# A change to a kernel

A Trainium2 kernel in raw Bass. Each change is traced through the code before it is run; then its result is given, and at the end why.

## The inputs

From the reference program:

~~~python
D_MODEL = 1024
BATCH = 1
SEQ = 512
DEPTH = 2
CTX_LEN = 256
GRID_W = 64
Q_BLOCK = 128
ROPE_THETA = 10000.0
EPS = 1e-6
F_GROUPS = 4
F_GROUP_DIM = 128
F_WIDTH = F_GROUPS * F_GROUP_DIM
MLA_HEADS = 8
MLA_Q_RANK = 256
MLA_KV_RANK = 256
MLA_NOPE_DIM = 64
MLA_ROPE_DIM = 32
MLA_QK_DIM = MLA_NOPE_DIM + MLA_ROPE_DIM
MLA_V_DIM = 64
MLA_WIDTH = MLA_HEADS * MLA_V_DIM
GQA_HEADS = 8
GQA_KV_HEADS = 2
GQA_GROUP = GQA_HEADS // GQA_KV_HEADS
GQA_HEAD_DIM = 64
GQA_WIDTH = GQA_HEADS * GQA_HEAD_DIM
GQA_KV_WIDTH = GQA_KV_HEADS * GQA_HEAD_DIM
N_BRANCHES = 3
D_FF = 4 * D_MODEL
N_MOD = 6
KV_COLS = MLA_KV_RANK + MLA_ROPE_DIM + 2 * GQA_KV_WIDTH
KV_SPLITS = (MLA_KV_RANK, MLA_KV_RANK + MLA_ROPE_DIM, MLA_KV_RANK + MLA_ROPE_DIM + GQA_KV_WIDTH)
REST_SPLITS = (F_WIDTH, F_WIDTH + MLA_Q_RANK, F_WIDTH + MLA_Q_RANK + GQA_WIDTH)
IN_COLS = KV_COLS + F_WIDTH + MLA_Q_RANK + GQA_WIDTH + N_BRANCHES * D_MODEL
HEAD_DIM = 64
N_A_LAYERS = DEPTH // 2
MEM_HEADS = 4
def setup_inputs(seed=0):
    out = dict(first_inputs(seed))
    for name, value in second_inputs(seed + 1).items():
        if name != "x":
            out[name + "_2"] = value
    return out
def setup_inputs(seed=0):
    import zlib
    import numpy as np
    out = dict(_drawn_inputs(seed))
    spreads = {}
    factors = {'ctx': 7.273,
     'b_ada': 4.072,
     'b_gate': 8.0,
     'mla_q_g': 8.0,
     'mla_kv_g': 8.0,
     'w_uq': 6.29,
     'w_uk': 6.879,
     'gqa_q_g': 8.0,
     'gqa_k_g': 8.0,
     'a_norm_2': 3.991,
     'a_q_norm_2': 8.0,
     'a_k_norm_2': 7.757,
     'a_lambda_q1_2': 3.689,
     'a_subln_2': 7.095,
     'kv_norm_2': 8.0,
     'b_norm_2': 8.0,
     'mem_norm_2': 8.0,
     'mem_q_norm_2': 8.0,
     'mem_k_norm_2': 8.0}
    for name, (base, spread) in spreads.items():
        noise = np.random.default_rng([zlib.crc32(name.encode()), seed]).standard_normal(out[name].shape)
        drawn = base * np.exp(spread * noise) if base else spread * noise
        out[name] = __import__('jax').numpy.asarray(drawn.astype(out[name].dtype))
    for name, factor in factors.items():
        out[name] = (out[name] * factor).astype(out[name].dtype)
    return out
~~~

## The kernel

This version passes the check below. Parts that the changes do not touch are left out, as marked.

~~~python
from collections import namedtuple
from contextlib import ExitStack, contextmanager
import itertools
from math import sqrt
import numpy as np
import concourse.bass as bass
from concourse import mybir
F32 = mybir.dt.float32
F32R = mybir.dt.float32r
I32 = mybir.dt.int32
ALU = mybir.AluOpType
ACT = mybir.ActivationFunctionType
AX_X = mybir.AxisListType.X
ds = bass.ds
P = 128
D = 1024
KD = D // P
S, M = 512, 256
T = S + M
XT, CT, NT = S // P, M // P, T // P
DEPTH = 2
# ... lines 22 to 52 left out
        self.sem, self.n = sem, 0
class Chain:
    def __init__(self, sem):
        self.sem, self.base, self.k = sem, 0, 0
    def link(self, eng, ins):
        self.k += 1
        ins.then_inc(self.sem, 1)
        eng.wait_ge(self.sem, self.base + self.k)
# ... lines 61 to 78 left out
def build(nc, A, out):
    ctx = ExitStack()
    with ctx:
        def sb(name, *shape, dt=F32):
            return ctx.enter_context(nc.sbuf_tensor(name, [P, *shape], dt))
# ... lines 84 to 89 left out
        def signal(name):
            return Signal(ctx.enter_context(nc.semaphore(name)))
# ... lines 92 to 97 left out
        HT = placed("HT", KD, T)
        ring = [placed(f"ring{s}", SLOT) for s in range(SLOTS)]
        U = placed("U", 34128)
        ident = sb("ident", P)
        rope = sb("rope", XT, 96)
        modc = sb("modc", DEPTH, 6 * KD, 2)
# ... lines 104 to 119 left out
        MIX = view(0, KD, T)
# ... lines 121 to 133 left out
        ps = ctx.enter_context(nc.psum_tensor("ps", [P, 8, 512], F32))
# ... lines 135 to 138 left out
        HT_LO = rounded_view("ht_lo", "HT", 0, KD, T)
# ... lines 140 to 146 left out
        tile_stored = [signal(f"tile_stored{i}") for i in range(2)]
        xn_ready = signal("xn_ready")
        scores_ready = signal("scores_ready")
        o_done = signal("o_done")
        var_ready = signal("var_ready")
        root_ready = signal("root_ready")
        turn_done = signal("turn_done")
# ... lines 154 to 159 stand in the diff
        scales_ready = signal("scales_ready")
        wo_loaded = signal("wo_loaded")
        g_loaded = signal("g_loaded")
        gb_loaded = signal("gb_loaded")
        gb_scaled = signal("gb_scaled")
        tile_gained = signal("tile_gained")
# ... lines 166 to 214 left out
        act_chain = Chain(ctx.enter_context(nc.semaphore("act_chain")))
# ... lines 216 to 228 left out
        def split_operand(src, hi, lo, n):
            with block() as b:
                @b.scalar
                def _(act):
                    for k in range(KD):
                        act.activation(hi[:, k, 0:n], src[:, k, 0:n], ACT.Copy).then_inc(act_done.sem, 1)
# ... lines 235 to 253 left out
        def gemm(G, mms, evac, depth, split=None, join=True, ready=None, loads=None, macs=None, behind=None, between=None, pieced=None, given=False, beside=None, middle=None):
            n, parts, issue = streams[at_stream[0]]
            at_stream[0] += 1
            with block(join) as b:
# ... lines 258 to 306 left out
                if split:
                    name, cols, hi, pieces, *more = split
                    scale = more[0] if more else (None, None)
                    cols = cols if isinstance(cols, tuple) else (cols, cols)
                    def splitter(eng):
                        def body(i):
                            for s in range(SLOTS):
# ... lines 314 to 319 left out
                                for q in range(pieces):
# ... lines 321 to 331 left out
                                    eng.tensor_tensor(LO[s][:, piece], w, h.bitcast(F32),
                                                      ALU.subtract).then_inc(w_split[s].sem, 1)
# ... lines 334 to 396 left out
        def ada_biases():
            with block(False) as b:
# ... lines 399 to 406 left out
                def _(dve):
                    dve.wait_ge(bias_turned.sem, 1)
                    turned = ps[:, 7, 0:DEPTH * 6 * KD].rearrange("p (l j) -> p l j", l=DEPTH)
# ... lines 410 to 443 left out
        class Macs:
# ... lines 445 to 455 left out
            def store(self, sp, u):
                l, part, half = self.units[u]
# ... lines 458 to 461 left out
            def sp(self, sp, slot_index):
# ... lines 463 to 471 left out
                if u is not None:
                    l, part, half = self.units[u]
# ... lines 474 to 481 left out
            def load(self, sp, u, q):
                l, part, half = self.units[u]
# ... lines 484 to 525 left out
            def take(self, dve, slot_index):
# ... lines 527 to 529 left out
                l, part, half = self.units[u]
                dve.wait_ge(mac_summed.sem, self.base + u + 1)
                if part % 3 == 2:
                    dve.wait_ge(mac_bias.sem, 32 * (self.row_base + self.rows[u + 1]))
                    dve.tensor_tensor(MAC_ROW[0:2, :], ps[0:2, self.bank, :], MAC_ROW[0:2, :], ALU.add).then_inc(mac_taken.sem, 1)
# ... lines 535 to 541 left out
        def small(l, b):
                @b.sync
                def _(sp):
                    with nc.allow_non_contiguous_dma("columns of small parameters"):
                        for part in range(2):
                            sp.dma_start(bgate[:, part, :], A["b_gate"][l].rearrange("(j p) -> p j", p=P)).then_inc(loaded.sem, 16)
# ... lines 548 to 553 left out
        RSTD = stat[:, 44:50]
        SHIFT = stat[:, 122:128]
# ... lines 556 to 562 left out
        ROOT = stat[:, 240:336]
        def inverse_root(dve, v, n):
            r, half = ROOT[:, 0:n], stat[:, 336:336 + n]
            dve_chain.link(dve, dve.reciprocal(r, r))
            dve_chain.link(dve, dve.tensor_tensor(half, r, r, ALU.mult))
            dve_chain.link(dve, dve.tensor_tensor(half, half, v, ALU.mult))
            dve_chain.link(dve, dve.tensor_scalar(half, half, -0.5, 1.5, ALU.mult, ALU.add))
            dve_chain.link(dve, dve.tensor_tensor(v, r, half, ALU.mult))
        Pass = namedtuple("Pass", "xn turned taken hi ht var root")
        def tile_pass(nt, roots):
            p = Pass(xn_ready.n, turn_done.n, turn_taken.n, hi_ready.n, ht_ready.n, var_ready.n, root_ready.n)
            for sg in (xn_ready, turn_done, turn_taken, hi_ready, ht_ready):
# ... lines 575 to 578 left out
        def spread(dve, p, t, eps, j, square=False):
            r, half, v = ROOT[:, t:t + 1], stat[:, 336 + t:337 + t], RSTD[:, t:t + 1]
# ... lines 581 to 589 left out
            dve_chain.link(dve, dve.tensor_scalar(half, r, v, r, ALU.mult, ALU.mult))
            dve_chain.link(dve, dve.tensor_scalar(half, half, -0.5, 1.5, ALU.mult, ALU.add))
            dve_chain.link(dve, dve.tensor_scalar(v, half, r, None, ALU.mult))
# ... lines 593 to 595 left out
        def gain_bias(dve, t):
            x = X[:, t, :]
            dve_chain.link(dve, dve.scalar_tensor_tensor(x, x, MV[:, t, 0:1], GB_ROWS[:, 0, :], ALU.subtract, ALU.mult))
            dve.scalar_tensor_tensor(x, x, RSTD[:, t:t + 1], GB_ROWS[:, 1, :], ALU.mult, ALU.add).then_inc(tile_gained.sem, 1)
            dve.wait_ge(tile_gained.sem, tile_gained.n + t + 1)
        def keep_warm(pe, bank, n):
            for _ in range(n):
                pe.matmul(ps[:, bank, 0:P], ident[:, :], ident[:, :], start=True, stop=True)
        def turn_tile(pe, p, n, xn, bank, warm=0):
            if n >= 2:
                pe.wait_ge(turn_taken.sem, p.taken + n - 1)
            keep_warm(pe, bank, warm)
            pe.wait_ge(xn_ready.sem, p.xn + n + 1)
            for k in range(KD):
                last = pe.transpose(ps[:, bank + k // 4, k % 4 * P:(k % 4 + 1) * P], xn[:, k * P:(k + 1) * P], ident[:, :])
            last.then_inc(turn_done.sem, 1)
        def place_tile(act, p, l, part, t, bank, n=KD):
            who = 0 if t < XT else 1
            tokens = slice(t * P, (t + 1) * P)
            act.wait_ge(turn_done.sem, p.turned + t + 1)
            for k in range(n):
                last = act.activation(HT[:, k, tokens], ps[:, bank + k // 4, k % 4 * P:(k % 4 + 1) * P], ACT.Identity,
                                      scale=modc[:, l, (part + 1) * KD + k, who:who + 1],
                                      bias=modc[:, l, part * KD + k, who:who + 1])
            last.then_inc(turn_taken.sem, 1)
        def round_tile(act, p, t, n=None):
# ... lines 622 to 627 stand in the diff
            for k in range(KD):
                last = act.activation(HT[:, k, tokens], ps[:, bank + k // 4, k % 4 * P:(k % 4 + 1) * P], ACT.Identity,
                                      scale=gains[:, int(t >= XT), k:k + 1])
            last.then_inc(turn_taken.sem, 1)
        def rest_tile(pool, p, t, n=None):
            tokens = slice(t * P, (t + 1) * P)
            pool.wait_ge(hi_ready.sem, p.hi + (t if n is None else n) + 1)
            pool.tensor_tensor(HT_LO[:, :, tokens], HT[:, :, tokens], HT_HI[:, :, tokens].bitcast(F32),
                               ALU.subtract).then_inc(ht_ready.sem, 1)
        def store_hi(sp, p):
            sp.wait_ge(hi_ready.sem, p.hi + NT)
            sp.dma_start(hi_d, HT_HI[:, :, :].bitcast(F32)).then_inc(hi_stored.sem, 16)
# ... lines 640 to 643 left out
        def first_ht():
            p = tile_pass(NT, NT)
            ada_biases()
            with block(False) as b:
                @b.vector
                def _(dve):
                    for t in range(NT):
# ... lines 651 to 655 left out
                        dve.tensor_scalar(XNS[:, t, :], X[:, t, :], MV[:, t, 0:1], RSTD[:, t:t + 1],
                                          ALU.subtract, ALU.mult).then_inc(xn_ready.sem, 1)
                @b.scalar
                def _(act):
                    def copied(c):
                        act.wait_ge(mod_made.sem, c + 1)
                        act.activation(MODROW[:, c * 512:(c + 1) * 512], ps[0:2, 4 + c % 3, :], ACT.Copy).then_inc(mod_copied.sem, 1)
                    copied(0)
                    for t in range(NT):
# ... lines 665 to 667 left out
                        if t == 4:
                            act.wait_ge(ring_full[0].sem, 16)
                            for q in range(4):
                                act.activation(PROJECT_W[0][:, first_piece(q)], ring[0][:, first_piece(q)],
                                               ACT.Copy).then_inc(w_rounded[0].sem, 1)
                    copied(3)
                @b.gpsimd
                def _(pool):
                    for q in range(4):
                        pool.wait_ge(w_rounded[0].sem, q + 1)
                        pool.tensor_tensor(LO[0][:, first_piece(q)], ring[0][:, first_piece(q)],
                                           PROJECT_W[0][:, first_piece(q)].bitcast(F32), ALU.subtract).then_inc(w_split[0].sem, 1)
# ... lines 680 to 699 left out
        def place_half(dve, p, t):
            who = 0 if t < XT else 1
            tokens = slice(t * P, (t + 1) * P)
            dve.wait_ge(mod_ready.sem, 1)
            dve.wait_ge(turn_done.sem, p.turned + t + 1)
# ... lines 705 to 714 left out
        HT_HI = rounded_view("ht_hi", "U", at_ot, KD, T)
        PROJECT_W = [rounded_view(f"project_w_hi{s}", "U", at_xn + D + s * KD * 320, KD * 320) for s in range(SLOTS)]
        def project(nt, width, col, dst, join=True, ready=None, macs=None, given=False, beside=None, more=False):
            def mms(s, g, d):
                tokens = slice(g * P, (g + 1) * P)
                return [(4 + d, width, [p for k in range(KD) for p in parts(HT_HI[:, k, tokens], HT_LO[:, k, tokens],
                                                                           *weight_parts(s, PROJECT_W, width, k, 0, width))])]
            def evac(b, n):
                @b.scalar
                def _(act):
                    def body(i):
                        for s in range(2):
                            for g in range(nt):
                                d = s * nt + g
                                act.wait_ge(mm_done.sem, i * (2 * nt) + mm_done.n + d + 1)
                                act.activation(dst[:, g, ds(i * (2 * width) + col + s * width, width)],
                                               ps[:, 4 + d % 4, 0:width], ACT.Copy).then_inc(evac_done.sem, 1)
# ... lines 732 to 746 left out
        def fourier(nt):
# ... lines 748 to 753 left out
            with block() as b:
# ... lines 755 to 786 left out
                def _(act):
                    def sums(i):
                        t0, n, toks, step, f = groups[i]
                        half = toks // 2
                        for trig in range(2):
# ... lines 792 to 794 left out
                            act.activation(to[:, half + 1:toks], src[:, half - 1:0:-1], ACT.Copy,
                                           scale=(1 - 2 * trig) * sqrt(step)).then_inc(evac_done.sem, 1)
                    def transform(i):
                        t0, n, toks, step, f = groups[i]
                        act.wait_ge(mm_done.sem, mm_done.n + transform_at(i))
                        act.activation(FT[:, f, t0 * P:t0 * P + toks], ps[:, 4 + i % 2, 0:toks],
                                       ACT.Copy).then_inc(evac_done.sem, 1)
# ... lines 802 to 930 left out
        def up(nt, nq):
# ... lines 932 to 942 left out
            with block(False) as b:
# ... lines 944 to 953 left out
                def _(act):
                    for g, (pairs, cols, dst, gain) in enumerate(groups):
# ... lines 956 to 959 left out
                        (act.activation(dst, src, ACT.Copy) if gain is None else
                         act.activation(dst, src, ACT.Copy, scale=gain)).then_inc(evac_done.sem, 1)
# ... lines 962 to 1009 left out
        RX = [P1[:, 2 * i:2 * i + 2, 0:256] for i in range(2)]
        RC = [view(at_pr + 2560 + i * 256, 1, 256) for i in range(2)]
# ... lines 1012 to 1018 left out
        def attend(l, nq):
# ... lines 1020 to 1074 left out
            with block(False) as b:
# ... lines 1076 to 1178 left out
                def _(act):
                    def piece(h, i):
# ... lines 1181 to 1183 left out
                        for what, tiles, at in piece_parts(h, i):
                            c0, c1 = tiles[0] * P, (tiles[-1] + 1) * P
# ... lines 1186 to 1202 left out
                    def inverse_sums(h, part):
                        r = h % 2 * HD
                        ones = slice(HD - r, P - r)
                        bank, rec, n = ((5 + h % 2, RX, S), (7, RC, M))[part]
# ... lines 1207 to 1225 left out
                def _(dve):
                    def piece_rest(h, i):
# ... lines 1228 to 1235 left out
                        for what, tiles, at in piece_parts(h, i):
                            c0, c1 = tiles[0] * P, (tiles[-1] + 1) * P
# ... lines 1238 to 1255 left out
                    def rounded(g):
# ... lines 1257 to 1261 left out
                    def output(h, part):
                        r = h % 2 * HD
                        v, ones = slice(r, r + HD), slice(HD - r, P - r)
                        bank, rec, c0, c1 = ((5 + h % 2, RX, 0, S), (7, RC, S, T))[part]
# ... lines 1266 to 1293 left out
                def _(pool):
                    def rest(g):
# ... lines 1296 to 1301 left out
                        pool.tensor_tensor(PL[g % PB][:, :], PF[g % PB], PH[g % PB][:, :].bitcast(F32),
                                           ALU.subtract).then_inc(p_split.sem, 1)
                    def head_values(h, part):
# ... lines 1305 to 1314 left out
                        else:
                            pool.wait_ge(v_rounded.sem, vr_0 + n + 1)
                            pool.tensor_tensor(VB[p][:, :, cols], src, VA[p][:, :, cols].bitcast(F32),
                                               ALU.subtract).then_inc(v_split.sem, 1)
# ... lines 1319 to 1373 left out
        def gated(l, nq, macs):
# ... lines 1375 to 1421 left out
            def evac(b, n):
                @b.scalar
                def _(act):
# ... lines 1425 to 1432 left out
                    for j in range(KD):
                        act.wait_ge(o_taken.sem, o_taken.n - H2 + 2 * j + 2)
                        act.activation(OT_HI[:, j, 0:nq * P], OT[:, j, 0:nq * P], ACT.Copy).then_inc(ot_rounded.sem, 1)
                        if j == 3:
                            weights(0, slice(4, PIECES))
                    for u in range(n):
                        for g, (br, (c0, c1)) in enumerate(order(u)):
                            act.wait_ge(mm_done.sem, mm_done.n + u * G + g + 1)
                            act.wait_ge(evac_done.sem, evac_done.n + u * G + g)
                            act.activation(SIG[c0 // 512][:, 0:c1 - c0], ps[:, 2 * (g % 3), 0:c1 - c0], ACT.Sigmoid,
                                           bias=bgate[:, 0, ds(u + br * KD, 1)]).then_inc(act_done.sem, 1)
# ... lines 1444 to 1461 left out
                def _(dve):
                    for j in range(KD):
                        dve.wait_ge(ot_rounded.sem, ot_rounded.n + j + 1)
                        dve.tensor_tensor(OT_LO[:, j, 0:nq * P], OT[:, j, 0:nq * P], OT_HI[:, j, 0:nq * P].bitcast(F32),
                                          ALU.subtract).then_inc(ot_split.sem, 1)
                    for u in range(n):
                        begun = set()
                        for g, (br, (c0, c1)) in enumerate(order(u)):
                            dve.wait_ge(act_done.sem, act_done.n + u * G + g + 1)
                            gate, y = SIG[c0 // 512][:, 0:c1 - c0], ps[:, 2 * (g % 3) + 1, 0:c1 - c0]
                            mix = MIX[:, u, c0:c1]
                            if c0 in begun:
                                dve_chain.link(dve, dve.tensor_tensor(gate, gate, y, ALU.mult))
                                dve.wait_ge(evac_done.sem, evac_done.n + u * G + g)
                                dve.tensor_tensor(mix, mix, gate, ALU.add).then_inc(evac_done.sem, 1)
                            else:
                                dve.tensor_tensor(mix, gate, y, ALU.mult).then_inc(evac_done.sem, 1)
# ... lines 1479 to 1489 left out
            def loads(sp, free):
# ... lines 1491 to 1497 left out
                for who in range(2 - l):
                    sp.dma_start(G_ROWS[:, who, :], mod_d[l, who, 2 * D:3 * D].partition_broadcast(P)).then_inc(g_loaded.sem, 16)
# ... lines 1500 to 1526 left out
        def mix_turn_bank(l, t):
            return wo_bank(l, t) if t in mix_late(l).values() else 2 * (t % 2)
        def mix_norm(l, nq, G, macs):
# ... lines 1530 to 1533 left out
            late = mix_late(l).values()
# ... lines 1535 to 1538 left out
            with block(False) as b:
# ... lines 1540 to 1597 left out
                def _(act):
                    act.wait_ge(mixed.sem, mixed_now)
                    def first_weights():
                        act.wait_ge(ring_full[1].sem, ring_full[1].n + 16)
                        for q in range(W_PIECES // 2):
                            two = slice(q * 2 * WN // W_PIECES, (q + 1) * 2 * WN // W_PIECES)
                            act.activation(W_HI[1][:, two], ring[1][:, two], ACT.Copy).then_inc(w_rounded[1].sem, 1)
                    def placed(t):
                        place_tile(act, p, l, 3, t, mix_turn_bank(l, t))
                    for t in range(nq):
# ... lines 1608 to 1621 left out
                        if t in ((1,) if l else (1, 2, 5)):
                            act.wait_ge(turn_done.sem, p.turned + (4 if t == 5 else t))
                        act.activation(mix_xn(l, t), X[:, t, :], ACT.Identity, scale=RSTD[:, t:t + 1],
                                       bias=SHIFT[:, t:t + 1]).then_inc(xn_ready.sem, 1)
                @b.gpsimd
                def _(pool):
# ... lines 1628 to 1630 left out
                    for q in range(W_PIECES):
                        piece = slice(q * WN // W_PIECES, (q + 1) * WN // W_PIECES)
                        pool.wait_ge(w_rounded[1].sem, w_rounded[1].n + q // 2 + 1)
                        last = pool.tensor_tensor(W_LO[1][:, piece], ring[1][:, piece], W_HI[1][:, piece].bitcast(F32),
                                                  ALU.subtract)
                    last.then_inc(w_split[1].sem, 1)
                    for t in range(nq):
                        if t not in late:
                            if l == 0 and t + 3 < nq:
                                pool.wait_ge(tile_gained.sem, gained + t + 3)
                            rest_tile(pool, p, t)
# ... lines 1642 to 1654 left out
        CH = 4
        CHUNKS = DFF // (CH * P)
        WN = KD * CH * P
        W_PIECES = 8
        at_a = at_xn + D
        A_HI = [rounded_view(f"a_hi{c}", "U", at, CH, T) for c, at in enumerate((at_a, 0))]
        A_LO = [rounded_view(f"a_lo{c}", "U", at, CH, T) for c, at in enumerate((at_a + CH * T, CH * T))]
        W_HI = [rounded_view(f"w_hi{c}", "U", at, WN) for c, at in enumerate((at_a + 2 * CH * T, KD * T))]
# ... lines 1663 to 1666 left out
        def w1_chunk(sp, l, s, c):
            sp.dma_start(slot(s, KD, CH * P), rows(A["w1"][l])[:, :, c * CH * P:(c + 1) * CH * P]).then_inc(ring_full[s].sem, 16)
        def w2_chunk(sp, l, s, c, halves=1):
            n = CH // halves
            for i in range(halves):
                first = (c * CH + i * n) * P
                sp.dma_start(slot(s, n, D, i * n * D), A["w2"][l][first:first + n * P, :].rearrange(
                    "(k p) n -> p k n", k=n)).then_inc((late_full if i else ring_full[s]).sem, 16)
        def mlp(l, nq, mix, wo_done_at):
# ... lines 1676 to 1678 left out
            G, Z = CH * nh, 2 * nq
            def halves_of(c):
                return halves if c else first_halves
            def groups(c):
                return CH * len(halves_of(c))
            def at(c, g=0):
                return g + sum(groups(i) for i in range(c))
            h_ready, h_taken, a_ready = mm_done, evac_done, dve_done
            rounded, split = w_rounded, w_split
            next_w2, next_w1 = min(3, G // 2), 4
            W1, W2 = 0, 1
# ... lines 1690 to 1695 stand in the diff
            xn = XN if more else view(32448, D)
            gained = tile_gained.n
            next_hi = (PROJECT_W if more else A_W)[0]
            next_n = KD * (KV_COLS // 2 if more else 320)
            def next_piece(q):
                return slice(q * next_n // 4, (q + 1) * next_n // 4)
            def half_of(i):
                return slice(i * WN // 2, (i + 1) * WN // 2)
            def weights(s, tile, n0, n1, w2):
                shape = "p (k n) -> p k n"
                width = D if w2 else CH * P
# ... lines 1707 to 1709 left out
            with block(False) as b:
                @b.sync
                def _(sp):
                    sp.wait_ge(z_ready.sem, wo_done_at)
                    w1_chunk(sp, l, W1, 1)
                    sp.wait_ge(ht_ready.sem, mix.ht + nq)
                    sp.wait_ge(mac_stored.sem, mac_stored.n)
                    for who in range(2):
                        sp.dma_start(G_ROWS[:, who, :], mod_d[l, who, 5 * D:6 * D].partition_broadcast(P)
# ... lines 1719 to 1738 left out
                @b.tensor
                def _(pe):
                    def hidden(c):
                        w = W1 if c else W2
                        pe.wait_ge(split[w].sem, split[w].n + c)
                        for g in range(groups(c)):
# ... lines 1745 to 1757 stand in the diff
                                    last = pe.matmul(ps[:, g % 4, 0:c1 - c0], lhsT, rhs,
                                                     start=(k + j == 0), stop=(k == KD - 1 and j == 2))
                            last.then_inc(h_ready.sem, 1)
                    def products(z, c, s, tiles, start, stop):
                        t, h = z // 2, z % 2
                        pairs = [pair for k in tiles for pair in parts(
# ... lines 1764 to 1769 left out
                    def output(z, base, chunks):
                        pe.wait_ge(z_taken.sem, z_taken.n + base + z - 3)
                        for i, (c, s) in enumerate(chunks):
                            last = products(z, c, s, range(CH), i == 0, i == len(chunks) - 1)
# ... lines 1774 to 1786 left out
                    for z in range(4):
                        pe.wait_ge(z_taken.sem, z_taken.n + (LAST - 1) * Z + z - 3)
                        products(z, LAST - 1, W2, range(CH), True, False)
                    for n, t in enumerate(mem):
                        turn_tile(pe, p, n, X[:, t, :], 2 * n)
                    for half in range(2):
                        pe.wait_ge(split[W1].sem, split[W1].n + CHUNKS + half)
                        for z in range(4):
                            last = products(z, LAST, W1, range(half * CH // 2, (half + 1) * CH // 2), False, half == 1)
                            if half:
# ... lines 1797 to 1804 left out
                placed_at = {3: 3} if l else late
                @b.scalar
                def _(act):
                    def relu(c, g):
                        c0, c1 = halves_of(c)[g // CH]
                        act.wait_ge(h_ready.sem, h_ready.n + at(c, g) + 1)
                        act.wait_ge(a_ready.sem, a_ready.n + at(c, g) - 1)
                        act.activation(RELU[:, g % 2, 0:c1 - c0], ps[:, g % 4, 0:c1 - c0], ACT.Relu).then_inc(h_taken.sem, 1)
                    def round_(s, n, w=slice(0, WN)):
# ... lines 1814 to 1817 left out
                        act.activation(W_HI[s][:, w], ring[s][:, w], ACT.Copy).then_inc(rounded[s].sem, 1)
                    for c in range(CHUNKS):
                        if c == 4 and not more:
                            second_turns(act)
                        if c == 5:
                            for n, t in enumerate(mem):
                                root(act, p, t, n)
# ... lines 1825 to 1832 stand in the diff
                                else:
                                    round_(W1, 0)
                            relu(c, g)
                        if 0 < c < LAST:
                            round_(W1, c)
                    for half in range(2):
                        round_(W1, LAST + half, half_of(half))
                    def placed(t):
                        if more:
                            place_tile(act, p, l + 1, 0, t, 2 * (t % 2))
                        else:
                            gain_tile(act, p, first + t, t, 2 * (t % 2))
                    for n, t in enumerate(mem):
                        gain_tile(act, p, n, t, 2 * n)
                        round_tile(act, p, t, n)
                    for t in range(nq):
# ... lines 1849 to 1851 left out
                        if t >= 2:
                            round_tile(act, p, t - 2, first + t - 2)
                        if t == nq - 1:
                            act.wait_ge(z_ready.sem, z_ready.n + LAST * Z)
                            act.wait_ge(ring_full[W1].sem, ring_full[W1].n + 16 * (CHUNKS + 1))
                            for q in range(4):
                                act.activation(next_hi[:, next_piece(q)], ring[W1][:, next_piece(q)],
                                               ACT.Copy).then_inc(rounded[W1].sem, 1)
                            placed(t - 1)
                        root(act, p, t, first + 2 * t + 1)
                        if t == nq - 1:
                            round_tile(act, p, t - 1, first + t - 1)
                        act.wait_ge(scales_ready.sem, scales_ready.n + t + 1)
                        if t:
                            act.wait_ge(turn_done.sem, p.turned + first + t)
                        if more:
                            act.activation(xn, X[:, t, :], ACT.Identity, scale=RSTD[:, t:t + 1],
                                           bias=SHIFT[:, t:t + 1]).then_inc(xn_ready.sem, 1)
                        else:
                            act.activation(xn, X[:, t, :], ACT.Copy, scale=RSTD[:, t:t + 1]).then_inc(xn_ready.sem, 1)
                    placed(nq - 1)
                    round_tile(act, p, nq - 1, first + nq - 1)
                @b.vector
                def _(dve):
                    def hidden(c, g):
                        f, (c0, c1) = g % CH, halves_of(c)[g // CH]
                        r = RELU[:, g % 2, 0:c1 - c0]
                        hi, lo = A_HI[c % 2][:, f, c0:c1], A_LO[c % 2][:, f, c0:c1]
# ... lines 1880 to 1882 left out
                        dve.tensor_tensor(lo, r, hi.bitcast(F32), ALU.subtract).then_inc(a_ready.sem, 1)
                    def rest(s, n, w=slice(0, WN)):
                        dve.wait_ge(rounded[s].sem, rounded[s].n + n + 1)
                        dve.tensor_tensor(W_LO[s][:, w], ring[s][:, w], W_HI[s][:, w].bitcast(F32),
                                          ALU.subtract).then_inc(split[s].sem, 1)
# ... lines 1888 to 1895 left out
                    for c in range(CHUNKS):
                        if c == 4 and not more:
                            second_angles(dve)
                        if c == 5:
                            for n, t in enumerate(mem):
                                spread(dve, p, t, EPS, n, True)
                                dve.tensor_scalar(X[:, t, :], X[:, t, :], RSTD[:, t:t + 1], None,
# ... lines 1903 to 1908 stand in the diff
                                else:
                                    rest(W1, 0)
                            hidden(c, g)
                        if c == 0:
                            dve.wait_ge(g_loaded.sem, g_loaded.n + 32)
                        for z in range(Z):
                            if z == next_w1 and 0 < c < LAST:
                                rest(W1, c)
                            if 0 < c < LAST:
                                output((c - 1) * Z, z)
                    for half in range(2):
                        rest(W1, LAST + half, half_of(half))
# ... lines 1921 to 1923 left out
                            output((LAST - 1) * Z, 2 * t + h)
                        dve.wait_ge(z_taken.sem, z_taken.n + (LAST - 1) * Z + 2 * t + 2)
                        spread(dve, p, t, EPS, first + 2 * t)
                        gain_bias(dve, t)
                        spread(dve, p, t, EPS, first + 2 * t + 1, not more)
                        dve.tensor_scalar(SHIFT[:, t:t + 1], MV[:, t, 0:1], RSTD[:, t:t + 1], -1.0, ALU.mult,
                                          ALU.mult).then_inc(scales_ready.sem, 1)
# ... lines 1931 to 1937 stand in the diff
                        if t == nq - 3:
                            for q in range(4):
                                pool.wait_ge(rounded[W1].sem, rounded[W1].n + CHUNKS + 2 + q)
                                pool.tensor_tensor(LO[W1][:, next_piece(q)], ring[W1][:, next_piece(q)],
                                                   next_hi[:, next_piece(q)].bitcast(F32), ALU.subtract).then_inc(split[W1].sem, 1)
                        if t + 2 < nq:
                            pool.wait_ge(tile_gained.sem, gained + t + 3)
                        rest_tile(pool, p, t, first + t)
# ... lines 1946 to 1950 left out
            for s, n, halves in ((W1, CHUNKS, 2), (W2, LAST, 1)):
                rounded[s].n += n + halves - 1
# ... lines 1953 to 1987 left out
        rot = modc[:, 0, 0:2 * XT * R2 // 4, :].rearrange("p a b -> p (a b)").rearrange("p (t f) -> p t f", t=XT)
# ... lines 1989 to 2058 left out
        def project2(tiles, width, src, dst, w_hi=None, join=True, ready=None, bank=0, behind=None, beside=None,
                     gain=None, by=("vector", "vector"), between=None, given=False):
            n0 = len(tiles)
            def mms(s, g, d):
                t = tiles[g]
                tokens = slice(t * P, (t + 1) * P)
# ... lines 2065 to 2070 left out
            def evac(b, n):
                @b.scalar
                def _(act):
                    def body(i):
                        for s in range(2):
                            for g in range(n0):
# ... lines 2077 to 2080 left out
                                act.activation(dst[:, g, ds(i * (2 * width) + s * width, width)],
                                               ps[:, bank + d % 4, 0:width], ACT.Copy).then_inc(evac_done.sem, 1)
# ... lines 2083 to 2085 left out
        def features(tiles, src, dst, func, w_hi, by="vector", beside=None, hi=None, lo=None, scale=1.0, join=True, gain=None,
# ... lines 2087 to 2090 left out
            def evac(b, n):
                @b.scalar
                def _(act):
                    for g in range(2 * tiles):
# ... lines 2095 to 2097 left out
                        if hi:
                            act.activation(dst[:, g, :], ps[:, g % 4, :], func, scale=scale)
                            act.activation(hi[g][:, :], ps[:, g % 4, :], func, scale=scale).then_inc(evac_done.sem, 1)
                        else:
                            act.activation(dst[:, g, :], ps[:, bank + g % 4, :], func).then_inc(evac_done.sem, 1)
# ... lines 2103 to 2117 left out
        class HeadNorms:
# ... lines 2119 to 2150 left out
            def turned(self, dve):
# ... lines 2152 to 2168 left out
        class Out:
# ... lines 2170 to 2183 left out
            def round(self, act, i, which=range(KD)):
                act.wait_ge(ring_full[i].sem, self.full[i] + 16)
                for k in [self.order[n] for n in which]:
                    act.activation(OUT_W[self.l][i][k][:, :], slot(i, KD, 512)[:, k, :], ACT.Copy).then_inc(w_rounded[i].sem, 1)
            def rest(self, dve, i, which=range(KD)):
                for n in which:
                    k = self.order[n]
                    dve.wait_ge(w_rounded[i].sem, self.rounded[i] + n + 1)
                    dve.tensor_tensor(self.lo[i][:, k, :], slot(i, KD, 512)[:, k, :], OUT_W[self.l][i][k][:, :].bitcast(F32),
                                      ALU.subtract).then_inc(w_split[i].sem, 1)
            def products(self, pe, i, t, k):
                tokens = slice(t * P, (t + 1) * P)
# ... lines 2196 to 2250 left out
        class Entry:
# ... lines 2252 to 2258 left out
            def bank(self, t):
# ... lines 2260 to 2262 left out
            def norm(self, dve, t):
# ... lines 2264 to 2266 left out
                if 2 <= t < XT:
                    dve.wait_ge(turn_done.sem, self.p.turned + t - 1)
                dve.tensor_scalar(self.source(t), X[:, t, :], RSTD[:, t:t + 1], None, ALU.mult).then_inc(xn_ready.sem, 1)
            def place(self, act, t):
                act.wait_ge(turn_done.sem, self.p.turned + t + 1)
                tokens = slice(t * P, (t + 1) * P)
# ... lines 2273 to 2285 left out
                last.then_inc(turn_taken.sem, 1)
            def rest(self, pool, t):
                pool.wait_ge(turn_taken.sem, self.p.taken + t + 1)
                tokens = slice(t * P, (t + 1) * P)
# ... lines 2290 to 2296 left out
                last.then_inc(ht_ready.sem, 1)
# ... lines 2298 to 2302 left out
            def weights_rounded(self, act, q):
                act.wait_ge(w_scaled.sem, q + 1)
                c = slice(q * 768, (q + 1) * 768)
                act.activation(B_W[0][:, c], ring[0][:, c], ACT.Copy).then_inc(w_rounded[0].sem, 1)
            def weights_rest(self, pool, q):
                pool.wait_ge(w_rounded[0].sem, self.rounded + q + 1)
                c = slice(q * 768, (q + 1) * 768)
                pool.tensor_tensor(LO[0][:, c], ring[0][:, c], B_W[0][:, c].bitcast(F32),
                                   ALU.subtract).then_inc(w_split[0].sem, 1)
# ... lines 2312 to 2358 left out
        class Sticks:
# ... lines 2360 to 2367 left out
            def bank(self, u, h):
# ... lines 2369 to 2387 left out
            def logs(self, act, u):
# ... lines 2389 to 2395 left out
                act.activation(a, a, ACT.Ln, bias=1.0).then_inc(log_ready.sem, 1)
# ... lines 2397 to 2432 left out
            def run(self, out, gates):
# ... lines 2434 to 2443 left out
                with block(False) as b:
# ... lines 2445 to 2511 left out
                    def _(dve):
                        def rest(u):
# ... lines 2514 to 2557 left out
        def softmaxes(l, qm, front, norms=None, sticks=None):
# ... lines 2559 to 2724 left out
            with block(False) as b:
# ... lines 2726 to 2879 left out
                def _(dve):
# ... lines 2881 to 2900 left out
                    def rest(g):
# ... lines 2902 to 3079 left out
        def second_block():
# ... lines 3081 to 3087 left out
            taken = evac_done.n
# ... lines 3089 to 3187 left out
        def memory_and_queries(split_b, entry):
            def mms(s, g, d):
# ... lines 3190 to 3194 left out
                tokens = slice(g * P, (g + 1) * P)
# ... lines 3196 to 3223 left out
            features(tiles, src, dst, ACT.Silu, w_hi, ("rest", "gpsimd"), beside, join=False, bank=4, between=between,
                     middle=middle, loads=loads)
# ... lines 3226 to 3246 left out
        for l in range(DEPTH):
# ... lines 3248 to 3267 left out
            G = gated(l, nq, macs)
            mix, wo_done_at = mix_norm(l, nq, G, macs)
            now = mlp(l, nq, mix, wo_done_at)
        second_block()
def constants():
# ... lines 3273 to 3282 left out
    scale = 1.0 / sqrt(S * P)
# ... lines 3284 to 3310 left out
~~~

## The check

Each version is built for the chip and then run in the instruction-level simulator with its race detector on. The run must end, and the outputs must be finite and agree with the reference within bounds. A version can fail by a data race, a semaphore race, a deadlock, NaN or inf, wrong values, a read of memory that it has not written, or a refusal by the build. The simulator fills memory that was never written with NaN and refuses most reads of bytes that still belong to an earlier tile.

## Change 1, to the kernel above

~~~diff
--- before.py
+++ after.py
@@ -154,6 +154,8 @@
         turn_taken = signal("turn_taken")
         hi_ready = signal("hi_ready")
         ht_ready = signal("ht_ready")
+        late_hi = signal("late_hi")
+        late_lo = signal("late_lo")
         hi_stored = signal("hi_stored")
         dft_loaded = signal("dft_loaded")
         hi_back = signal("hi_back")
@@ -622,6 +624,34 @@
             tokens = slice(t * P, (t + 1) * P)
             act.wait_ge(turn_taken.sem, p.taken + (t if n is None else n) + 1)
             act.activation(HT_HI[:, :, tokens], HT[:, :, tokens], ACT.Copy).then_inc(hi_ready.sem, 1)
+        def place_in_halves(act, p, l, part, t, bank):
+            who = 0 if t < XT else 1
+            tokens = slice(t * P, (t + 1) * P)
+            act.wait_ge(turn_done.sem, p.turned + t + 1)
+            for half in range(2):
+                ks = range(half * KD // 2, (half + 1) * KD // 2)
+                for k in ks:
+                    last = act.activation(HT[:, k, tokens], ps[:, bank + k // 4, k % 4 * P:(k % 4 + 1) * P], ACT.Identity,
+                                          scale=modc[:, l, (part + 1) * KD + k, who:who + 1],
+                                          bias=modc[:, l, part * KD + k, who:who + 1])
+                if half:
+                    last.then_inc(turn_taken.sem, 1)
+                    act.wait_ge(turn_taken.sem, p.taken + t + 1)
+                else:
+                    act_chain.link(act, last)
+                rounded = act.activation(HT_HI[:, ks[0]:ks[-1] + 1, tokens], HT[:, ks[0]:ks[-1] + 1, tokens], ACT.Copy)
+                rounded.then_inc((hi_ready if half else late_hi).sem, 1)
+        def rest_in_halves(dve, p, l, t):
+            tokens = slice(t * P, (t + 1) * P)
+            for half in range(2):
+                ks = slice(half * KD // 2, (half + 1) * KD // 2)
+                if half:
+                    dve.wait_ge(hi_ready.sem, p.hi + t + 1)
+                else:
+                    dve.wait_ge(late_hi.sem, l + 1)
+                rest = dve.tensor_tensor(HT_LO[:, ks, tokens], HT[:, ks, tokens], HT_HI[:, ks, tokens].bitcast(F32),
+                                         ALU.subtract)
+                rest.then_inc((ht_ready if half else late_lo).sem, 1)
         def gain_tile(act, p, n, t, bank):
             tokens = slice(t * P, (t + 1) * P)
             act.wait_ge(turn_done.sem, p.turned + n + 1)
@@ -1690,6 +1720,7 @@
             LAST = CHUNKS - 1
             more = l + 1 < DEPTH
             late = mix_late(l)
+            last_late = late[max(late)]
             mem = [] if more else range(XT, NT)
             first = len(mem)
             p = tile_pass(nq + first, 2 * nq + first)
@@ -1745,13 +1776,18 @@
                             f, (c0, c1) = g % CH, halves_of(c)[g // CH]
                             if c == 0 and g in late:
                                 turn_tile(pe, mix, late[g], mix_xn(l, late[g]), mix_turn_bank(l, late[g]))
+                            ends_late = c == 0 and g % CH == 0 and c1 == nq * P
                             if c == 0 and g % CH == 0:
-                                pe.wait_ge(ht_ready.sem, mix.ht + c1 // P)
+                                pe.wait_ge(ht_ready.sem, mix.ht + c1 // P - int(ends_late))
+                            if ends_late:
+                                pe.wait_ge(late_lo.sem, l + 1)
                             if c == 0 and g in (0, 2):
                                 pe.wait_ge(turn_taken.sem, mix.taken + nq - 3 + g // 2)
                             if at(c, g) >= 3:
                                 pe.wait_ge(h_taken.sem, h_taken.n + at(c, g) - 3)
                             for k in range(KD):
+                                if ends_late and k == KD // 2:
+                                    pe.wait_ge(ht_ready.sem, mix.ht + nq)
                                 hi, lo = weights(w, k, f * P, (f + 1) * P, False)
                                 x = HT_HI[:, k, c0:c1], HT_LO[:, k, c0:c1]
                                 for j, (lhsT, rhs) in enumerate(parts(hi, lo, *x)):
@@ -1825,8 +1861,11 @@
                         for g in range(groups(c)):
                             if c == 0 and g in placed_at:
                                 t = placed_at[g]
-                                place_tile(act, mix, l, 3, t, mix_turn_bank(l, t))
-                                round_tile(act, mix, t)
+                                if t == last_late:
+                                    place_in_halves(act, mix, l, 3, t, mix_turn_bank(l, t))
+                                else:
+                                    place_tile(act, mix, l, 3, t, mix_turn_bank(l, t))
+                                    round_tile(act, mix, t)
                             if g == (next_w2 if c else max(late) + 1):
                                 if c:
                                     round_(W2, c - 1)
@@ -1903,6 +1942,8 @@
                                                   ALU.mult).then_inc(xn_ready.sem, 1)
                         dve.wait_ge(z_ready.sem, z_ready.n + (c - 1) * Z)
                         for g in range(groups(c)):
+                            if c == 0 and placed_at.get(g) == last_late:
+                                rest_in_halves(dve, mix, l, last_late)
                             if g == (next_w2 if c else max(late) + 1):
                                 if c:
                                     rest(W2, c - 1)
@@ -1931,7 +1972,8 @@
                 @b.gpsimd
                 def _(pool):
                     for t in late.values():
-                        rest_tile(pool, mix, t)
+                        if t != last_late:
+                            rest_tile(pool, mix, t)
                     for n, t in enumerate(mem):
                         rest_tile(pool, p, t, n)
                     for t in range(nq):
~~~

### Trace

1. The diff, hunk by hunk.
 - Two new semaphores, `late_hi` and `late_lo`.
 - `place_in_halves` (ACT): reads `ps` at `bank`, `bank+1`; writes `HT` and `HT_HI`; uses `turn_taken`, `act_chain`, `late_hi`, `hi_ready`. `rest_in_halves` (DVE): reads `HT`, `HT_HI`; writes `HT_LO`; uses `late_hi`, `hi_ready`, `late_lo`, `ht_ready`.
 - `last_late = late[max(late)]`.
 - PE `hidden`: wait on `ht_ready` lowered by one for the group that ends at `nq * P`, plus `late_lo`, plus a full `ht_ready` wait at `k == 4`.
 - ACT: the last late tile uses `place_in_halves`.
 - DVE: `rest_in_halves` before `hidden(0, g)`.
 - Pool: the last late tile is skipped.

2. ACT, first half. Four activations write `HT[:, 0..3, tokens]`; the fourth goes through `act_chain.link(act, last)`, which increments and waits. The ScalarE queue is strict FIFO, so the fourth completion covers the other three. The `ACT.Copy` into `HT_HI[:, 0:4, tokens]` then increments `late_hi`. Tile indices: half 0 gives `ks = range(0, 4)`, half 1 gives `range(4, 8)`, and `ks[-1] + 1` is 4 and 8. No slice overlaps or falls outside `KD = 8`.

3. ACT, second half. `last.then_inc(turn_taken.sem, 1)` is followed by a wait for `p.taken + t + 1`. Tiles are taken in order, so that value needs this increment. The copy then increments `hi_ready`. Totals per layer are still one `turn_taken` and one `hi_ready` for the tile, so the `tile_pass` bases hold.

4. Does another use of `act_chain` break its count? `link` raises `k` once per increment, as the builder traces straight code here. The wait is always for the current total. This closes.

5. DVE arithmetic. `HT_LO = rounded_view("ht_lo", "HT", 0, KD, T)` lies on `HT` itself, so the subtraction is in place. Half 0 changes only k 0..3, after `late_hi >= l + 1`, hence after ACT has read those columns. ACT's second copy reads k 4..7, which DVE touches only after `hi_ready >= p.hi + t + 1`. Only ACT increments `hi_ready`, once per tile, so that count is exact. Output is float32r as on Pool, SBUF only, both inputs start at partition 0. Legal.

6. `late_hi` and `late_lo` values. Each gets one increment per layer: 1 in l=0, 2 in l=1, waited as `l + 1`. One engine increments each. This closes, given that `placed_at` contains `last_late` in both layers: for l=0 it is `late`; for l=1 it is `{3: 3}` with nq = 4, whose only tile must be the last one. `mix_late` is left out, but a last late tile other than 3 would also contradict the old ACT code, which places tile 3 there.

7. Can it deadlock? PE turns the tile at a key of `late`, before its matmuls of that group. ACT places it before `relu(0, g)`, DVE splits it before `hidden(0, g)`, and PE needs it only at the group that ends at `nq * P`, which is the first of the final column range. The earlier groups depend on nothing from it. Neither DVE nor ACT waits for the matmuls of a later PE group there. No cycle appears in the printed lines.

8. PE within the ending group. For k 0..3 it reads the final tile under `late_lo`; before k = 4 it waits `ht_ready >= mix.ht + nq`. For later groups of that range PE has already passed the full wait. The final tile itself is covered.

9. Now the other tiles of that range. The new wait is `pe.wait_ge(ht_ready.sem, mix.ht + c1 // P - int(ends_late))`, that is `mix.ht + 5` for l=0 (nq = 6) and `mix.ht + 3` for l=1. It is meant to say that tiles 0..nq-2 have their `HT_LO`. Who increments `ht_ready`? `rest_tile` on Pool for tiles 0..nq-2, and now `rest_in_halves` on DVE for tile nq-1.
 Before the change all nq increments came from one Pool queue in tile order, so any threshold named a prefix of tiles. Is the DVE increment ordered after Pool's increment for tile nq-2?

10. Test for l=0. Pool for tile 4 waits `hi_ready >= mix.hi + 5`, then subtracts 8 x 128 elements per partition and increments. DVE's second half waits `hi_ready >= mix.hi + 6`, an ACT increment. ACT reaches it through `turn_done` for tile 5, its own chain and `turn_taken`. None of these waits on `ht_ready`. DVE's earlier work, `hidden(0, g)`, waits on ACT's results of PE groups. PE's turn of tile 5 waits only on `turn_taken` and `xn_ready`.

11. Could an earlier PE wait supply the order? At g = 0 the wait covers the first column range. One bank holds 512 fp32, so with nq*P = 768 the first range ends at tile 4 at most and gives `mix.ht + 4` or less. Tile 4's increment, the fifth, is not in it. Only an additional middle range ending at 640 before tile 5 is turned would order it; `first_halves` is left out. The waits at g 0 and 2 for `turn_taken` at `nq - 3` and `nq - 2` do not concern Pool's output.

12. Values on the bad interleaving: Pool has posted tiles 0..3, so `ht_ready` is `mix.ht + 4`. DVE finishes both halves of tile 5: `late_lo = 1`, `ht_ready = mix.ht + 5`. PE's wait for `mix.ht + 5` is met, and so is `late_lo >= 1`. PE then reads `HT_LO[:, 0..3, 512:640]` while Pool may still be subtracting there. The fifth count can be met by either of two unordered increments. Pool's share normally ends earlier in time, since ACT still has nine or ten instructions for tile 5 after it, but time is not an order.
 For l=1 the same holds with tiles 2 and 3, if the first range ends before tile 2.

13. Remaining places. SP waits for `mix.ht + nq`, the full total, which needs both engines and is exact. Pool's later `rest_tile(pool, p, t, ...)` uses fresh bases; PE has waited for the full total by then. PSUM: `place_in_halves` reads the same banks as `place_tile` and releases them after half 1, as before. No new space is taken except two semaphores.

14. Weighing. Data flow for the last tile is sound. The weak point is `ht_ready`, now raised by Pool and DVE without order and awaited by PE at a partial count of nq-1. The values would likely be right on the simulated timing, so the failure expected is the detector reporting the semaphore wait. The underlying read of `HT_LO` of tile nq-2 would be the same fault seen as a data race, ranked second. A pass rests on unseen column ranges that order tile nq-2 first.

Verdict before the run: it fails with a semaphore race (chance of passing: 27 in 100).

### Result

The version failed with a semaphore race.

~~~text
SemaphoreRace: DVE (I-12661) increments semaphore 118:ht_ready from 11 to 12 and is not ordered after PE (I-9428)'s wait for it >= 11, which can be met by Pool (I-13712) (incremented it to 11) and also by this update: on hardware the wait may pass after either.
~~~

## Trying a fix

Step 12 found it: `mix.ht` is 6, PE (I-9428) waits for 6 + 5 = 11, Pool (I-13712) is `rest_tile`, and DVE (I-12661) is the second half of `rest_in_halves`. That increment must come after Pool's; a DVE wait there keeps the existing totals.

~~~diff
--- before.py
+++ after.py
@@ -647,4 +647,5 @@
                 ks = slice(half * KD // 2, (half + 1) * KD // 2)
                 if half:
+                    dve.wait_ge(ht_ready.sem, p.ht + t)
                     dve.wait_ge(hi_ready.sem, p.hi + t + 1)
                 else:
~~~

The DVE wait counts exactly the `t` increments of Pool for tiles 0 to nq-2, so DVE's own is ordered after every one that PE's partial wait counts. Pool's late tiles need only ACT's `hi_ready`, which needs no later DVE work, so no cycle shows. The totals and `late_lo` stay as they were. What remains is a fault in left-out lines, such as a tile order in `mix_late` that differs, or one that the first report hid. Chance of passing: 88 in 100.

The patched version passed the check.

The run confirms that the added DVE wait satisfies the check; the patched version was not run on a chip. The patch cures the fault: DVE's `ht_ready` increment now follows all the Pool increments that PE's partial wait counts. It gives up the overlap of DVE's second-half subtraction, and of the DVE work queued behind it, with Pool's remaining tiles of the mix pass, and keeps the split of the last tile. The printed code shows no other place to mend.

## Why change 1 failed

A partial count names particular tiles only while no other increment can stand in for one that it counts. An increment that the wait did not count is safe when ordered after the wait, or after the increments that the wait counted. Before the change Pool alone raised `ht_ready` in the mix pass, tile by tile, which gave the second kind of order.

The chip could be harmed too: the Trainium skill's page "Trainium Architecture — The Big Picture" says that the engines run in parallel and synchronize only through semaphores, so a late Pool would let PE read `HT_LO` in mid-subtraction (not run).

The trace in hindsight. The forecast of a semaphore race was right. Steps 9 and 12 decided it and hold. Step 11 rested on the left-out `first_halves`, and step 6 on the left-out `mix_late`. The first result settles step 11's doubt for layer 0: no earlier range orders tile 4 first. Step 12's case for layer 1 stays unreported; the wait in the patched version uses `p.ht + t` and so serves both layers. The data race on `HT_LO` that step 14 ranked second comes from the same missing order, and the patched version closes it as well.

To carry over. When a change moves one of several increments of a counting semaphore to another engine, recheck every wait for less than the full total: it names particular tiles only if no increment that it does not count can stand in for one that it counts, as when each is ordered after the wait or after the increments that it counts.
